# A change to a kernel

A Trainium2 kernel in Tile. Each change is traced through the code before it is run; then its result is given, and at the end why.

## The inputs

From the reference program:

~~~python
D_MODEL = 1024
BATCH = 1
SEQ = 256
DEPTH = 2
GRID_W = 64
CTX_LEN = 256
N_MIXERS = 3
N_LAYERS_A = (DEPTH + 2) // N_MIXERS
N_LAYERS_B = (DEPTH + 1) // N_MIXERS
N_LAYERS_C = DEPTH // N_MIXERS
N_MOD = 6
HEAD_DIM = 64
N_HEADS = D_MODEL // (2 * HEAD_DIM)
V_HEAD_DIM = 2 * HEAD_DIM
Q_BLOCK = 128
ROPE_THETA = 10000.0
D_FF = 4 * D_MODEL
HYENA_EMB_DIM = 33
HYENA_FILTER_ORDER = 64
HYENA_SHORT_WIDTH = 3
HYENA_DECAY_TARGET = 1e-2
HYENA_FAST_DECAY_PCT = 0.3
HYENA_SLOW_DECAY_PCT = 1.5
CONV_WIDTH = 31
NORM_EPS = 1e-6
LN_EPS = 1e-5
DEPTH_2 = 1
MIX = D_MODEL // 2
GM_CHUNK = 128
GM_GROUPS = 4
GM_GW = MIX // GM_GROUPS
CONV_WIDTH_2 = 4
LRU_BLOCKS = 8
LRU_BW = MIX // LRU_BLOCKS
LRU_C = 8.0
N_HEADS_2 = 8
HEAD_DIM_2 = MIX // N_HEADS_2
N_KV = 2
HPG = N_HEADS_2 // N_KV
CMP_LEN = 32
CMP_STRIDE = 16
SLC_LEN = 64
SLC_TOPN = 8
WIN = 512
NSA_Q = N_HEADS_2 * HEAD_DIM_2
NSA_KV = N_KV * HEAD_DIM_2
POOL_WINDOWS = (2, 4, 8, 16)
POOL_GROUPS = len(POOL_WINDOWS)
EPS = 1e-6
def setup_inputs(seed=0):
    out = dict(first_inputs(seed))
    for name, value in second_inputs(seed + 1).items():
        if name != "x":
            out[name + "_2"] = value
    return out
def setup_inputs(seed=0):
    import zlib
    import numpy as np
    out = dict(_drawn_inputs(seed))
    spreads = {}
    factors = {'hy_b_short': 2.827,
     'hy_b_out': 29.431,
     'gm_norm_g_2': 32.541,
     'gm_b_2': 27.744,
     'lru_ba_2': 64.0,
     'lru_bx_2': 51.35,
     'cmp_pe_2': 59.614,
     'pool_scale_2': 22.033,
     'router_b_group_2': 56.104,
     'router_b_expert_2': 42.949,
     'final_norm_g_2': 8.366,
     'attn_subln': 3.244,
     'hy_b_in': 4.776,
     'conv_b_2': 6.045,
     'lru_wa_2': 3.603,
     'norm2_g_2': 8.0}
    for name, (base, spread) in spreads.items():
        noise = np.random.default_rng([zlib.crc32(name.encode()), seed]).standard_normal(out[name].shape)
        drawn = base * np.exp(spread * noise) if base else spread * noise
        out[name] = jnp.asarray(drawn.astype(out[name].dtype))
    for name, factor in factors.items():
        out[name] = (out[name] * factor).astype(out[name].dtype)
    return out
~~~

## The kernel

This version passes the check below. Parts that the changes do not touch are left out, as marked.

~~~python
import math
from contextlib import ExitStack, nullcontext
from functools import partial
from itertools import chain, cycle
import numpy as np
import concourse.bass as bass
import concourse.tile as tile
from concourse import mybir
from concourse._compat import with_exitstack
F32 = mybir.dt.float32
F32R = mybir.dt.float32r
BF16 = mybir.dt.bfloat16
# ... lines 13 to 15 left out
AX = mybir.AxisListType
PSUM = bass.MemoryType.PSUM
D = 1024
S = 256
# ... lines 20 to 26 stand in the diff
    f64 = np.float64
    p = np.arange(128)
    t = np.arange(256)
    out = {}
# ... lines 31 to 38 left out
    th = 2 * np.pi / 512 * (k + 0.5)
    fwd = np.outer(t, th)
# ... lines 41 to 56 left out
    out["iota"] = np.broadcast_to(np.arange(1, 65)[None, :], (128, 64))
# ... lines 58 to 72 left out
    ww = (np.float32(2.0 * math.pi) * t.astype(np.float32) / np.float32(256)).astype(np.float32)
# ... lines 74 to 83 left out
    cols, at = [], {}
# ... lines 85 to 87 left out
        at[name] = (o, v.shape[1])
# ... lines 89 to 92 left out
class Scratch:
    def __init__(self, t, names):
        self.t, self.at = t, {n: [2 * i, 2 * i + 1] for i, n in enumerate(names)}
    def tile(self, shape, dtype, name):
        i = self.at[name].pop(0)
        self.at[name].append(i)
        return self.t[:, i * 512:i * 512 + 512]
class Kernel:
    def __init__(self, ctx, tc, a, cst, out, dbg=None):
        self.tc, self.nc, self.a, self.cst, self.out = tc, tc.nc, a, cst, out
        self.dbg = dbg or {}
        P = lambda name, bufs, **kw: ctx.enter_context(tc.tile_pool(name=name, bufs=bufs, **kw))
        self.cp = P("cp", 1)
        self.sp = P("sp", 4)
        self.raw_st = ExitStack()
        self.rawp = self.raw_st.enter_context(self.pool("rawp", 3, side="right"))
        self.half_st = ExitStack()
        self.hip = self.half_st.enter_context(self.pool("hip", 5))
        self.lop = self.half_st.enter_context(self.pool("lop", 5))
        self.acc = P("acc", 4, space=PSUM)
        self.psp = P("psp", 4, space=PSUM)
# ... lines 114 to 118 left out
    def pool(self, name, bufs=1, side=None):
        return self.tc.tile_pool(name=name, bufs=bufs, reuse_waits="tile", side=side)
    def ps(self):
        return self.psp.tile([128, 512], F32, name="ps")
    def ps2(self):
        return self.acc.tile([128, 512], F32, name="acc")
# ... lines 125 to 129 left out
        t = (pool or self.cp).tile([128, n], F32, name="c_" + name)
        (eng or self.nc.scalar).dma_start(t[0:p, :], self.cst[0:p, o:o + n])
        return t
    def bcast(self, ap1d_off, tensor, n):
        return bass.AP(tensor=tensor.tensor, offset=tensor.offset + ap1d_off, ap=[[0, 128], [1, n]])
    def raw_tile(self):
        return self.rawp.tile([128, 2048], F32, name="raw")
    def raw(self, src, b=None):
        t = self.raw_tile()
        n = src.shape[1] * (src.shape[2] if len(src.shape) == 3 else 1)
        v = t[:, 0:n]
        if len(src.shape) == 3:
            v = v.rearrange("p (a b) -> p a b", a=src.shape[1])
        self.nc.sync.dma_start(v, src)
        return t
    def split(self, hi, lo, src, scale=None, pin=lambda ins: ins):
        nc = self.nc
        if scale is None:
            pin(nc.scalar.activation(hi, src, AF.Copy))
            pin(nc.vector.tensor_sub(lo, src, hi.bitcast(F32)))
        else:
            nc.scalar.activation(hi, src, AF.Copy, scale=scale)
            nc.vector.scalar_tensor_tensor(lo, src, scale, hi.bitcast(F32), op0=ALU.mult, op1=ALU.subtract)
    def weight_parts(self, src, by, raw=None):
        raw = self.raw(src) if raw is None else raw
        a, b = src.shape[1], src.shape[2]
        rv = raw.rearrange("p (a b) -> p a b", a=a)
        def half(h, pin=lambda ins: ins):
            hi = self.hip.tile([128, 1024], F32R, name="whi")
            lo = self.lop.tile([128, 1024], F32R, name="wlo")
# ... lines 160 to 166 left out
            self.split(hv, lv, v, pin=pin)
            return hv, lv
        return [partial(half, h) for h in range(2)]
    def weight(self, src, by, raw=None):
        return [f() for f in self.weight_parts(src, by, raw)]
    def mm3(self, out, lh, ll, rh, rl, start, stop, **kw):
        m = self.nc.tensor.matmul
        m(out, lh, rh, start=start, stop=False, **kw)
        m(out, lh, rl, start=False, stop=False, **kw)
        m(out, ll, rh, start=False, stop=stop, **kw)
    def small(self, n, name, p=128):
        return self.sp.tile([128, n], F32, name=name)
    def rstd(self, ss, n, name, scale=1.0 / D, eps=1e-6):
        r = self.small(n, name + "_r")
        self.nc.gpsimd.tensor_scalar(r, ss, scale, eps, op0=ALU.mult, op1=ALU.add)
# ... lines 182 to 184 left out
    def evac(self, out, src):
        self.nc.scalar.activation(out, src, AF.Copy)
# ... lines 187 to 191 left out
    def setup(self):
# ... lines 193 to 197 left out
        ident = cp.tile([128, 128], F32, name="ident")
        nc.gpsimd.memset(ident, 1.0)
        nc.gpsimd.affine_select(ident, ident, pattern=[[1, 128]], base=0, channel_multiplier=-1,
                                compare_op=ALU.is_equal, fill=0.0)
# ... lines 202 to 214 left out
        self.ident = ident
        self.ones = cp.tile([128, 128], F32, name="ones")
# ... lines 217 to 220 left out
        th = cp.tile([16, 128], F32, name="cth")
        nc.scalar.activation(th, rc, AF.Tanh, scale=0.5)
        nc.vector.scalar_tensor_tensor(th, th, 1.0, rc, op0=ALU.add, op1=ALU.mult)
        nc.vector.tensor_scalar(th, th, 0.5, None, op0=ALU.mult)
        self.k0 = cp.tile([128, 128], F32, name="k0")
        self.k1 = cp.tile([128, 128], F32, name="k1")
        self.k2 = cp.tile([128, 128], F32, name="k2")
        pt = self.ps()
# ... lines 229 to 253 left out
    def mod_first(self, pool):
        nc, a = self.nc, self.a
        w = a["w_mod"][0].rearrange("(k p) n -> p k n", p=128)
        ps = [self.ps() for _ in range(3)]
        am = [pool.tile([128, 512], F32, name=f"am{i}") for i in range(2)]
        for kc in range(8):
            raw = self.raw(w[:, kc, 0:2048])
# ... lines 261 to 271 left out
        pt = self.ps()
# ... lines 273 to 280 left out
        pt = self.ps()
# ... lines 282 to 297 left out
    def mod_gen(self, l, j, gain=None, gate=None):
        nc, a = self.nc, self.a
        acc = self.gp.tile([128, D], F32, name="macc")
# ... lines 301 to 304 left out
            g = self.gp.tile([128, D], F32, name="gate")
            nc.sync.dma_start(g, self.bcast(l * D, gate, D))
        for k2 in range(4):
            raw = self.raw(w[:, 2 * k2:2 * k2 + 2, j * D:j * D + D])
# ... lines 309 to 352 left out
        for _ in range(n):
# ... lines 354 to 357 left out
        for _ in gen:
# ... lines 359 to 369 left out
    def norm_u(self, src, t, G, sh, hi, lo, col=0):
# ... lines 371 to 373 left out
    def norm_steps(self, src, t, G, sh, hi, lo, bank, pin, col=0):
# ... lines 375 to 377 left out
        def sq():
            junk = tr.tile([128, D], BF16, name="junku", bufs=2)
            ss = self.small(2, "ss")
# ... lines 381 to 387 left out
        def turn():
# ... lines 389 to 418 left out
    def passage(self, carry, G, sh, hi, lo, srcs, early):
        nc, tr, h = self.nc, self.tr, self.h
        acc, gate = carry
        halves = [x for s in srcs for x in self.weight_parts(s, "k")]
        ww = [x() for x in halves[:early]]
        pin = self.tc.keep_in_program_order
        ps, yg, r = {}, {}, {}
# ... lines 426 to 429 left out
        def post(t):
            junk = tr.tile([128, D], BF16, name="junk", bufs=2)
            yg[t] = tr.tile([128, D], F32, name="yg", bufs=2)
            ss = self.small(2, "ssp")
            for b in range(2):
                c = 1 - b
                pin(nc.scalar.activation(junk[:, b * 512:b * 512 + 512], acc[t][b], AF.Square, scale=1.0 / 32,
                                         accum_out=ss[:, b:b + 1]))
# ... lines 438 to 441 left out
        def cols(t, i):
            ts = slice(t * 128, t * 128 + 128)
            if i == 0:
                ps[t] = self.ps2()
            for kc in range(8):
                wh, wl = ww[2 * i + kc // 4]
                self.mm3(ps[t][:, i * 256:i * 256 + 256], hi[:, kc, ts], lo[:, kc, ts], wh[:, kc % 4, :], wl[:, kc % 4, :],
                         start=(i == 0 and kc == 0), stop=(kc == 7), skip_group_check=True)
# ... lines 450 to 458 left out
    def units(self, acc, us, first=False, last=False, tmajor=False, ts=(0, 1), hs=(0, 1)):
        order = [(i, t) for t in ts for i in range(len(us))] if tmajor else [(i, t) for i in range(len(us)) for t in ts]
        for i, t in order:
            hi, lo, wh, wl = us[i]
            cs = slice(t * 128, t * 128 + 128)
            for h in hs:
                ds = slice(h * 512, h * 512 + 512)
                self.mm3(acc[t][h], hi[:, cs], lo[:, cs], wh[:, ds], wl[:, ds],
                         start=(first and i == 0), stop=(last and i == len(us) - 1))
# ... lines 468 to 470 left out
    def proj_t(self, ps, w, hi, lo, cols=slice(0, 256)):
# ... lines 472 to 656 left out
        acc = self.new_acc()
# ... lines 658 to 665 left out
        gate = self.bg_until(0, 2)
        self.units(acc, self.unit2(oT[3], wo[:, 6:8, :]), last=True, tmajor=True)
        return acc, gate
    def mlp(self, l, carry, kfp=None):
# ... lines 670 to 672 left out
        with self.pool(f"mlp{l}", 2) as pool:
# ... lines 674 to 701 left out
            def stage_first():
                pair = [[pool.tile([128, 2, 256], F32R, name=n, bufs=3) for n in ("hhi", "hlo")] for _ in range(2)]
                turns = []
                for t, ps in enumerate(cols):
# ... lines 706 to 709 left out
                    def turn(t=t, s=s):
# ... lines 711 to 734 left out
            us = stage_out(14) + stage_out(15)
            gate = self.bg_until(l, 5)
# ... lines 737 to 744 left out
    def filters(self, pool, kf):
        nc, a, tc = self.nc, self.a, self.tc
        k2 = self.k2
# ... lines 748 to 752 left out
        wo = self.rawp.tile([128, 2048], F32, name="raw")
# ... lines 754 to 757 left out
        for i in range(3):
# ... lines 759 to 767 left out
            mid = float(np.float32(np.floor((2 * math.pi - hi_) * 2 ** 21) / 2 ** 21))
# ... lines 769 to 780 left out
        draw = self.rawp.tile([128, 2048], F32, name="raw")
# ... lines 782 to 784 left out
        for half in range(2):
            hf = pool.tile([128, 2, 512], F32, name="hf")
# ... lines 787 to 818 left out
    def hyena(self, carry, kf):
        nc, a = self.nc, self.a
        k1 = self.k1
        w = a["hy_w_in"][0].rearrange("(k p) n -> p k n", p=128)
        wo = a["hy_w_out"][0].rearrange("(k p) n -> p k n", p=128)
        with ExitStack() as st:
# ... lines 825 to 831 left out
            cols = self.passage(carry, self.bg_until(1, 1), self.mod[1, 0], uhi, ulo,
                                [w[:, :, part * D:part * D + 256] for part in (1, 2)], 1)
            self.dump("h1", self.h)
            dp = st.enter_context(self.pool("hyd"))
            tabs = {}
            def table(name):
                thi = dp.tile([128, 2, 2, 256], F32R, name=name + "hi")
                tlo = dp.tile([128, 2, 2, 256], F32R, name=name + "lo")
# ... lines 840 to 861 left out
            def vx(half):
                for c2 in range(2):
# ... lines 864 to 871 left out
                    def turn(zs=zs, cs=slice(c2 * 256, c2 * 256 + 256)):
# ... lines 873 to 879 left out
                    if cc == 0:
# ... lines 881 to 885 left out
                        def first(sb=sb, conv=conv, turn=turn):
# ... lines 887 to 897 left out
                    for part in (1, 2):
                        ww = self.weight(srcs[part - 1], "c")
# ... lines 900 to 906 left out
            def x0s(c2):
                ww = self.weight(w[:, :, c2 * 256:c2 * 256 + 256], "c")
# ... lines 909 to 914 left out
            def dft(half, m, y=None):
                thi, tlo = tabs["dft"]
# ... lines 917 to 935 left out
            def idft(half, y):
                thi, tlo = tabs["idft"]
# ... lines 938 to 971 left out
            acc = self.new_acc()
            for t in range(2):
                for h in range(2):
                    nc.tensor.matmul(acc[t][h], self.ones[32 * h:32 * h + 1, :], brow[32 * h:32 * h + 1, :],
                                     start=True, stop=False)
            for cc, pair in r0:
                self.units(acc, self.unit2(pair, wo[:, cc:cc + 2, :]))
            us = []
            for cc, pair in idft(1, y1):
                us += self.unit2(pair, wo[:, cc:cc + 2, :])
            self.units(acc, us, last=True, tmajor=True)
            gate = self.bg_until(1, 2)
        self.open_tr()
        return acc, gate
    def hybrid(self, carry):
        nc, a = self.nc, self.a
        k2 = self.k2
# ... lines 989 to 991 left out
        with ExitStack() as st:
            pool = st.enter_context(self.pool("hb"))
            uhi, ulo = [self.up.tile([128, 8, 256], F32R, name="raw", bufs=2) for _ in range(2)]
            vps = self.passage(carry, k2[:, 0:8], None, uhi, ulo, [w[:, :, c:c + 256] for c in (512, 768)], 1)
            self.dump("h3", self.h)
# ... lines 997 to 1003 stand in the diff
            s_gm = ExitStack()
            gmp = s_gm.enter_context(self.pool("gm"))
            gm = self.gmlp(gmp, wp, ys[0], vps)
            next(gm)
            s_pl = ExitStack()
            plp = s_pl.enter_context(self.pool("pl"))
            plw = s_pl.enter_context(self.pool("plw", 2))
            pl = self.pool_mixer(plp, plw, ys[3])
            s_nsa = ExitStack()
            np_ = s_nsa.enter_context(self.pool("nsa", side="right"))
            nw = s_nsa.enter_context(self.pool("nsaw", 2, side="right"))
            qT, kv = self.nsa_in(np_)
            nsa = self.side(self.nsa(np_, nw, ys[2], qT, kv))
# ... lines 1017 to 1022 left out
            mp = s_mg.enter_context(self.pool("mg"))
            mg = mp.tile([128, 4, 512], F32, name="merged")
            s_lru = ExitStack()
            lp = s_lru.enter_context(self.pool("lru"))
            lw = s_lru.enter_context(self.pool("lruw", 2))
            lru = self.lru(lp, lw, ys[1])
            for n, b in enumerate((3, 0, 1, 2)):
                if b == 1:
# ... lines 1031 to 1034 left out
                    self.pre = self.raw_st.enter_context(self.pool("pre", NPRE, side="right"))
                for dp in range(4):
                    ps = self.hproj(3864 + b * D + dp * 256)
                    th = mp.tile([128, 512], F32, name="mgth", bufs=2)
                    nc.scalar.activation(th, ps, AF.Tanh, scale=0.5)
                    if dp % 2 == 0:
                        wbr = self.weight(wb[b][:, :, dp * 256:dp * 256 + 512], "c")
                    if n >= 2:
                        self.moe_prefetch(PRE[n - 2][dp])
                    pb = self.ps()
                    yh, yl = ys[b]
                    wh, wl = wbr[dp % 2]
                    for i in range(2):
                        for k in range(4):
                            cs = slice(i * 128, i * 128 + 128)
                            self.mm3(pb[:, i * 256:i * 256 + 256], wh[:, k, cs], wl[:, k, cs],
                                     yh[:, k, :], yl[:, k, :], start=(k == 0), stop=(k == 3))
                    self.tick()
                    if n == 0:
                        nc.vector.scalar_tensor_tensor(mg[:, dp], th, 1.0, pb, op0=ALU.add, op1=ALU.mult)
                    else:
                        nc.vector.scalar_tensor_tensor(th, th, 1.0, pb, op0=ALU.add, op1=ALU.mult)
                        nc.vector.tensor_add(mg[:, dp], mg[:, dp], th)
                    if n == 3:
                        mh, ml = (y[:, 2 * (dp % 2):2 * (dp % 2) + 2, :] for y in ys[3])
# ... lines 1060 to 1074 stand in the diff
                junk = mp.tile([128, 512], F32, name="mgth", bufs=2)
                self.units(acc, us, last=True, ts=(t,), hs=(h,))
                for f in todo:
                    f()
                todo = self.router_in(acc[t][h], t, h, hT, junk)
# ... lines 1080 to 1082 left out
        return acc
    def hproj(self, col):
        w, uhi, ulo = self.hb
        ww = self.weight(w[:, :, col:col + 256], "c")
        ps = self.ps()
        for i in range(2):
            self.proj_t(ps[:, i * 256:i * 256 + 256], ww[i], uhi, ulo)
            self.tick()
        return ps
    def gelu2(self, out, ps, wp):
# ... lines 1093 to 1097 left out
        nc.scalar.activation(s, s, AF.Tanh, scale=GELU_C)
        nc.vector.scalar_tensor_tensor(out, s, 1.0, ps, op0=ALU.add, op1=ALU.mult)
    def flat_split(self, y, sl, src, scale=None):
        hi, lo = (t[:, sl, :].rearrange("p a b -> p (a b)") for t in y)
        self.split(hi, lo, src, scale)
    def nsa_in(self, pool):
# ... lines 1104 to 1106 left out
        ps = [self.ps() for _ in range(2)]
        for k4 in range(2):
            raw = self.raw(w[:, 4 * k4:4 * k4 + 4, 2048:2560])
            for h in range(2):
                whi = self.hip.tile([128, 1024], F32R, name="whi")
                wlo = self.lop.tile([128, 1024], F32R, name="wlo")
                for k in range(2):
                    ks = slice(k * 512, k * 512 + 512)
# ... lines 1115 to 1134 left out
    def nsa(self, pool, wp, y, qT, kv):
        nc, a = self.nc, self.a
        w, uhi, ulo = self.hb
        ident = self.ident
# ... lines 1139 to 1141 left out
        src = a["cmp_pe_2"][0].rearrange("c l d -> (c l) d")
# ... lines 1143 to 1153 left out
        pt = self.ps()
# ... lines 1155 to 1159 left out
        for c in range(2):
            w1 = self.rawp.tile([128, 2048], F32, name="raw")
# ... lines 1162 to 1165 left out
            kk = []
# ... lines 1167 to 1181 left out
        hid = pool.tile([32, 128], F32, name="hid")
        hv = hps[0:32, 0:128]
        nc.scalar.activation(hid, hv, AF.Square)
        nc.vector.tensor_scalar(hid, hid, 0.044715, 1.0, op0=ALU.mult, op1=ALU.add)
        nc.vector.tensor_mul(hid, hid, hv)
        nc.scalar.activation(hid, hid, AF.Tanh, scale=GELU_C)
        nc.vector.scalar_tensor_tensor(hid, hid, 1.0, hv, op0=ALU.add, op1=ALU.mult)
# ... lines 1189 to 1197 left out
        pt = self.ps()
# ... lines 1199 to 1215 left out
        pt = self.ps()
# ... lines 1217 to 1292 left out
        def turn(es):
# ... lines 1294 to 1303 left out
        def values(c, g, eT):
# ... lines 1305 to 1311 left out
            hs = slice((j % 2) * 64, (j % 2) * 64 + 64)
# ... lines 1313 to 1321 left out
        us = [(c, g) for c in range(4) for g in range(2)]
# ... lines 1323 to 1338 left out
    def lru(self, pool, wp, y):
        nc, a = self.nc, self.a
        k2 = self.k2
# ... lines 1342 to 1427 left out
    def gmlp(self, pool, wp, y, vps):
# ... lines 1429 to 1432 left out
        gb = pool.tile([128, 4, 128], F32, name="gb")
# ... lines 1434 to 1440 left out
        def rest():
            ss = self.small(2, "vss")
# ... lines 1443 to 1446 left out
            pt = self.psp.tile([128, 4, 128], F32, name="ps")
# ... lines 1448 to 1479 left out
    def pool_mixer(self, pool, wp, y):
        nc, a = self.nc, self.a
        k2 = self.k2
# ... lines 1483 to 1485 left out
        Z = 16
        xs = []
        def rest():
            for g in range(4):
                x = xs[g]
                cur = x
                for k in range(g + 1):
                    d = 1 << k
                    nxt = wp.tile([128, Z + 256], F32, name="pls", bufs=3)
                    nc.vector.tensor_add(nxt[:, d:], cur[:, d:], cur[:, 0:Z + 256 - d])
                    if k < g:
                        nc.vector.memset(nxt[:, 0:d], 0.0)
                    cur = nxt
# ... lines 1499 to 1504 left out
                self.split(y[0][:, g, :], y[1][:, g, :], pt[:, 0:256], scale=k2[:, 40 + g:41 + g])
                yield
        for c2 in range(2):
            ps = self.hproj(3352 + c2 * 256)
            for i in range(2):
                x = pool.tile([128, Z + 256], F32, name=f"plx{2 * c2 + i}")
                nc.gpsimd.memset(x[:, 0:Z], 0.0)
                nc.scalar.activation(x[:, Z:], ps[:, i * 256:i * 256 + 256], AF.Copy)
                xs.append(x)
        return self.side(rest())
    def moe_prefetch(self, n):
        w = self.moe_weights(0)
        srcs = [w[i][:, :, 1024 * j:1024 * j + 1024] for i in range(2) for j in range(4)]
        w = self.moe_weights(2)
        srcs += [w[i][:, :, 1024 * j:1024 * j + 1024] for i in range(2) for j in range(4)]
        for _ in range(n):
            if len(self.fetched) < NPRE + 3:
                t = (self.pre if len(self.fetched) < NPRE else self.hby).tile([128, 2048], F32, name="raw")
                self.fetched.append(self.raw2(srcs[len(self.fetched)], t))
# ... lines 1524 to 1534 stand in the diff
        nc, a = self.nc, self.a
        self.wr = wr = self.up.tile([128, 8, 20], F32, name="wr")
        nc.scalar.dma_start(wr[:, :, 0:4], a["router_w_group_2"][0].rearrange("(k p) n -> p k n", p=128))
        nc.scalar.dma_start(wr[:, :, 4:20], a["router_w_expert_2"][0].rearrange("(k p) n -> p k n", p=128))
        self.br = br = self.up.tile([128, 20], F32, name="br")
        nc.scalar.dma_start(br[:, 0:4], self.bcast(0, a["router_b_group_2"], 4))
        nc.scalar.dma_start(br[:, 4:20], self.bcast(0, a["router_b_expert_2"], 16))
        nc.vector.tensor_mul(wr, wr, self.k2[:, 48:56, None].to_broadcast([128, 8, 20]))
        self.g2 = self.cp.tile([128, 8], F32, name="g2")
        nc.scalar.dma_start(self.g2, a["norm2_g_2"][0].rearrange("(p k) -> p k", k=8))
        self.lg = self.cp.tile([128, 2, 20], F32, name="r_lg")
        at = {"tri_lt": self.r1, "iota": self.r2[:, 0:64], "rank": self.r0[:, 0:36]}
        for n, dst in at.items():
            nc.scalar.dma_start(dst, self.c_dram(n))
        self.tri, self.iota, self.rank = at.values()
        self.rms = []
    def router_in(self, y, t, half, hT, junk):
        nc = self.nc
        h = self.h[:, t, half * 512:half * 512 + 512]
        if half == 0:
            self.ss = self.small(2, "ss")
# ... lines 1556 to 1563 stand in the diff
        hv = hT[:, 4 * half:4 * half + 4, t * 128:t * 128 + 128]
        if t and half:
            self.turned = nc.vector.tensor_copy(hv, pt.rearrange("p (a b) -> p a b", a=4))
        else:
            self.evac(hv, pt.rearrange("p (a b) -> p a b", a=4))
        if half:
# ... lines 1570 to 1575 stand in the diff
                nc.tensor.matmul(pr, hv[:, i, :], self.wr[:, 4 * half + i, :], start=(half == 0 and i == 0),
                                 stop=(half == 1 and i == 3))
        def norm():
            nc.vector.scalar_tensor_tensor(self.lg[:, t], pr, self.rms[t], self.br, op0=ALU.mult, op1=ALU.add)
        return [logits, norm] if half else [logits]
    def moe_weights(self, e):
        a = self.a
        return [a["moe_w_gate_2"][0, e:e + 2].rearrange("e (p k) n -> p e (k n)", p=128),
                a["moe_w_up_2"][0, e:e + 2].rearrange("e (p k) n -> p e (k n)", p=128),
                a["moe_w_down_2"][0, e:e + 2].rearrange("e (k p) n -> p e k n", p=128)]
# ... lines 1586 to 1613 stand in the diff
        buf = wp.tile([128, 512], F32, name="th", bufs=1)
        d = buf[:, 0:160].rearrange("p (s i j) -> p s i j", s=10, i=4)
        rk, ex, top = (buf[:, o:o + 40].rearrange("p (s e) -> p s e", s=10) for o in (160, 200, 240))
        V.tensor_tensor(d, X[:, :, None, :].to_broadcast([128, 10, 4, 4]), X[:, :, :, None].to_broadcast([128, 10, 4, 4]),
                        op=ALU.subtract)
        d16 = d.rearrange("p s i j -> p s (i j)")
        V.tensor_tensor(d16, d16, rank[:, None, 0:16].to_broadcast([128, 10, 16]), op=ALU.is_gt)
        V.tensor_reduce(rk, d, axis=AX.X, op=ALU.add)
        r4 = rk.rearrange("p (t s) e -> p t s e", t=2)
        go = px.tile([128, 2, 4], F32, name="r_go")
# ... lines 1624 to 1641 stand in the diff
        V.tensor_reduce(m, X, axis=AX.X, op=ALU.max)
        V.tensor_sub(ex, X, m[:, :, None].to_broadcast([128, 10, 4]))
        nc.scalar.activation(ex, ex, AF.Exp)
        V.tensor_mul(ex, ex, top)
        V.tensor_reduce(sm, ex, axis=AX.X, op=ALU.add)
        V.reciprocal(sm, sm)
        s5 = sm.rearrange("p (t s) -> p t s", t=2)
        V.tensor_mul(go, go, s5[:, :, 1:5])
        V.tensor_mul(go, go, s5[:, :, 0:1].to_broadcast([128, 2, 4]))
        V.tensor_mul(comb.rearrange("p t (g e) -> p t g e", g=4),
                     ex.rearrange("p (t s) e -> p t s e", t=2)[:, :, 1:5, :], gb)
        pn = self.ps()
        nc.tensor.matmul(pn[:, 0:16], self.ones, sel[:, 0], start=True, stop=False)
        nc.tensor.matmul(pn[:, 0:16], self.ones, sel[:, 1], start=False, stop=True)
        mxc = T("mxc")[:, 0:1]
        V.tensor_reduce(mxc, pn[:, 0:16], axis=AX.X, op=ALU.max)
        over = pool.tile([128, 1], I32, name="over")
# ... lines 1659 to 1702 stand in the diff
        with tc.If(rv > 0):
            with tc.For_i(0, 16, 1) as e:
                wg, wu = [a[n][0, bass.ds(e, 1)].rearrange("o (p k) n -> p (o k) n", p=128)
                          for n in ("moe_w_gate_2", "moe_w_up_2")]
                wd = a["moe_w_down_2"][0, bass.ds(e, 1)].rearrange("o (k p) n -> p (o k) n", p=128)
                for off in (64, 192):
# ... lines 1709 to 1756 stand in the diff
                if j:
# ... lines 1758 to 1797 stand in the diff
                nc.scalar.activation(th, ps, AF.Tanh, scale=0.5)
                nc.vector.scalar_tensor_tensor(th, th, 1.0, ps, op0=ALU.add, op1=ALU.mult)
        nc.vector.tensor_mul(th, th, gu[1])
        return th
    def moe_turn(self, th, hT):
        nc = self.nc
        pt = self.ps()
        for f in range(4):
            fs = slice(f * 128, f * 128 + 128)
            nc.tensor.transpose(pt[:, fs], th[:, fs], self.ident)
        self.evac(hT, pt)
        return hT.rearrange("p (a b) -> p a b", a=4)
    def moe_down(self, wp, hT, PT, cw, w, yacc):
        nc = self.nc
        ps = [self.ps() for _ in range(2)]
        for k in range(4):
            ww = w(k)
            for h in range(2):
                for e in range(2):
                    nc.tensor.matmul(ps[h][64 * e:64 * e + 64, :], hT[:, k, 64 * e:64 * e + 64],
                                     ww[e][:, h * 512:h * 512 + 512], start=(k == 0), stop=(k == 3), skip_group_check=True)
        for h in range(2):
            self.moe_add(wp, ps[h], h, PT, cw, yacc)
    def moe_add(self, wp, ps, h, PT, cw, yacc):
        nc = self.nc
        yh = wp.tile([128, 512], F32R, name="yeh")
        yl = wp.tile([128, 512], F32R, name="yel")
        self.split(yh, yl, ps, scale=cw)
        for t in range(2):
            lt = PT[:, t * 128:t * 128 + 128]
            nc.tensor.matmul(yacc[t][h], lt, yh, start=False, stop=True, skip_group_check=True)
            nc.tensor.matmul(yacc[t][h], lt, yl, start=False, stop=True, skip_group_check=True)
    def final(self, yacc, h, x, ss, g, wp):
        nc = self.nc
        for t in range(2):
# ... lines 1833 to 1839 stand in the diff
            o = self.out[0].rearrange("(t p) d -> p t d", p=128)
            for t in range(2):
                r = ss[:, 2 + t:3 + t]
# ... lines 1843 to 1853 stand in the diff
            self.gp = gp
            carry = self.layer0()
            self.setup_late()
            with self.pool("kfp") as kfp:
                self.open_tr()
                carry, kf = self.mlp(0, carry, kfp)
# ... lines 1860 to 1867 stand in the diff
    Kernel(ctx, tc, a, cst, out, dbg).build()
_INS = ['x', 'c', 'ctx', 'c_ctx', 'w_mod', 'b_mod', 'norm_mix_pre', 'norm_mix_post', 'norm_mlp_pre', 'norm_mlp_post',
        'w_mlp_in', 'w_mlp_out', 'attn_w_qkv', 'attn_w_out', 'attn_lambda', 'attn_subln', 'hy_w_in', 'hy_b_in',
# ... lines 1871 to 1875 left out
        'final_norm_g_2']
def kernel(**inputs):
# ... lines 1878 to 1887 left out
    out = nc.dram_tensor("out", (1, S, D), F32, kind="ExternalOutput").ap()
# ... lines 1889 to 1892 left out
~~~

## The check

Each version is built for the chip and then run in the instruction-level simulator with its race detector on. The run must end, and the outputs must be finite and agree with the reference within bounds. A version can fail by a data race, a semaphore race, a deadlock, NaN or inf, wrong values, a read of memory that it has not written, or a refusal by the build. The simulator fills memory that was never written with NaN and refuses most reads of bytes that still belong to an earlier tile. Tile gives a tile its slot at its first write; tiles of one tag take their slots in the order in which the code first writes them, while other ready work may be reordered; a deadlock over slots is found when the kernel is built. The race detector takes semaphore waits and drains, with what follows from them, as order. Queue order serves between TensorE's matmuls and transposes, except in the row-tile case below; on another engine it does not order a compute instruction's write after an earlier compute instruction's read, whatever the distance. It also counts as data races, when nothing orders them, two engines on one PSUM bank and 32-partition quadrant, reads included; two matmuls from different row tiles of one tiling mode into one bank and quadrant; and two Pool instructions in which different Q7 cores both read or both write the same 16 partitions, the cores being counted from each operand's start partition. A wait on an engine's compute instruction covers its earlier compute instructions. Most reads of SBUF or PSUM bytes last written under another tensor's name are refused, padding included.

## Change 1, to the kernel above

~~~diff
--- before.py
+++ after.py
@@ -20,7 +20,6 @@
 NEG = -1e30
 BG = (1, 1)
 NPRE = 7
-PAD = 72
 PRE = (2, 2, 2, 1), (1, 0, 1, 1)
 GELU_C = math.sqrt(2.0 / math.pi)
 def _host_consts():
@@ -997,7 +996,7 @@
             self.hby = self.raw_st.enter_context(self.pool("hby", 3, side="right"))
             self.gw = wp = Scratch(self.hby.tile([128, 2048], F32, name="raw"), ("g0", "g1"))
             ys = {b: self.hby.tile([128, 2, 4, 256], F32R, name="raw") for b in (0, 1)}
-            ys.update({b: pool.tile([128, 2, 4, 256], F32R, name=f"yb{b}") for b in (3, 2)})
+            ys.update({b: pool.tile([128, 2, 4, 256], F32R, name=f"yb{b}") for b in (2, 3)})
             ys = {b: (y[:, 0], y[:, 1]) for b, y in ys.items()}
             self.hb = (w, uhi, ulo)
             self.router_load()
@@ -1060,15 +1059,14 @@
                         self.split(mh.rearrange("p a b -> p (a b)"), ml.rearrange("p a b -> p (a b)"), mg[:, dp], scale=0.5)
                         if dp == 0:
                             acc = self.new_acc()
-                            for t in range(2):
-                                for h in range(2):
-                                    nc.tensor.matmul(acc[t][h], self.ident, self.h[:, t, h * 512:h * 512 + 512],
-                                                     start=True, stop=False)
                             us = []
                         us = us + self.unit2((mh, ml), wo[:, 2 * dp:2 * dp + 2, :])
                         if dp < 2:
-                            self.units(acc, us)
+                            self.units(acc, us, first=(dp == 0))
                             us = []
+                        elif dp == 2:
+                            self.units(acc, us[:1])
+                            us = us[1:]
             hT = mg.rearrange("p a (b c) -> p (a b) c", b=2)
             todo = []
             for t, h in ((0, 0), (0, 1), (1, 0), (1, 1)):
@@ -1524,11 +1522,18 @@
     def raw2(self, src, t=None):
         if t is None:
             p = next(self.ring)
-            t = p.tile([128, 2048], F32, name="raw", **({"bufs": 2} if p is self.up else {})) if p is not None else self.h.rearrange("p t d -> p (t d)")
-        if src is None:
+            if p is self.hip:
+                t = [q.tile([128, 1024], F32, name=n) for q, n in ((self.hip, "whi"), (self.lop, "wlo"))]
+            else:
+                t = p.tile([128, 2048], F32, name="raw", **({"bufs": 2} if p is self.up else {}))
+        if isinstance(t, list):
+            if src is not None:
+                for i in range(2):
+                    self.nc.sync.dma_start(t[i], src[:, i])
             return t
-        self.nc.sync.dma_start(t.rearrange("p (e n) -> p e n", e=2), src)
-        return t
+        if src is not None:
+            self.nc.sync.dma_start(t.rearrange("p (e n) -> p e n", e=2), src)
+        return [t[:, 0:1024], t[:, 1024:2048]]
     def fetch(self, src):
         return self.fetched.pop(0) if self.fetched else self.raw2(src)
     def router_load(self):
@@ -1556,8 +1561,8 @@
             if t == 0:
                 self.pr = self.ps()
         ss = self.ss
-        self.evac(h, y)
-        nc.vector.tensor_tensor_reduce(junk, y, h, 1.0, 0.0, ALU.mult, ALU.add, accum_out=ss[:, half:half + 1])
+        nc.vector.tensor_add(h, y, h)
+        nc.vector.tensor_tensor_reduce(junk, h, h, 1.0, 0.0, ALU.mult, ALU.add, accum_out=ss[:, half:half + 1])
         pt = self.ps()
         for i in range(4):
             nc.tensor.transpose(pt[:, i * 128:i * 128 + 128], h[:, i * 128:i * 128 + 128], self.ident)
@@ -1570,6 +1575,7 @@
             m = self.small(1, "sm")
             nc.gpsimd.tensor_tensor(m, ss[:, 0:1], ss[:, 1:2], op=ALU.add)
             self.rms.append(self.rstd(m, 1, "rs"))
+        self.evac(y, h)
         pr = self.pr[:, t * 20:t * 20 + 20]
         def logits():
             for i in range(4):
@@ -1586,28 +1592,21 @@
     def moe(self, yacc):
         nc, a, tc = self.nc, self.a, self.tc
         st = ExitStack()
+        post = st.enter_context(self.pool("post"))
         px = pool = st.enter_context(self.pool("moe"))
         wp = st.enter_context(self.pool("moew", 2))
-        thi = pool.tile([128, 2, D], F32R, name="thi")
-        tlo = pool.tile([128, 2, D], F32R, name="tlo")
-        xt = [pool.tile([128, 2048], F32, name="xe")]
-        pool.tile([128, PAD], F32, name="pad")
-        post = [st.enter_context(self.pool(f"post{i}")) for i in range(4)]
-        first = [post[1]] + [self.rawp] * 3 + [self.up] * 2 + [post[0], post[2], None, post[3]]
-        loop = [self.pre] * NPRE + [self.hby] * 3 + [post[1]] + [self.rawp] * 3 + [post[0], post[2], None, post[3]]
-        self.ring = chain(first, cycle(loop))
+        first = [self.hip] * 2 + [self.rawp] * 2 + [self.up] * 2
+        last = [self.rawp, post] + [self.hip] * 3
+        loop = [self.pre] * NPRE + [self.hby] * 3 + first[:-1] + last
+        self.ring = chain(first + last, cycle(loop))
+        xt = [pool.tile([128, 1024], F32, name=f"xe{i}") for i in range(2)]
         tri, iota, rank, lg = self.tri, self.iota, self.rank, self.lg
         sel = pool.tile([128, 2, 16], F32, name="sel")
         comb = pool.tile([128, 2, 16], F32, name="comb")
         slot = pool.tile([128, 2, 16], F32, name="slot")
         V = nc.vector
-        self.moe_t = (thi, tlo, iota)
-        def unit(t):
-            for h in range(2):
-                hs = slice(h * 512, h * 512 + 512)
-                self.split(thi[:, t, hs], tlo[:, t, hs], yacc[t][h], scale=self.rms[t])
-        with tc.issue_after(self.turned.ins):
-            unit(0)
+        for t in range(2):
+            nc.scalar.activation(self.h[:, t], self.h[:, t], AF.Copy, scale=self.rms[t])
         T = lambda n, *s: px.tile([128, 10] + list(s), F32, name="r_" + n)
         X = lg.rearrange("p t (s e) -> p (t s) e", e=4)
         m, sm = T("m"), T("sm")
@@ -1624,18 +1623,19 @@
         t4 = top.rearrange("p (t s) e -> p t s e", t=2)
         V.tensor_scalar(go, r4[:, :, 0, :], 0.5, None, op0=ALU.is_lt)
         gb = go[:, :, :, None].to_broadcast([128, 2, 4, 4])
-        last = V.scalar_tensor_tensor(sel.rearrange("p t (g e) -> p t g e", g=4), r4[:, :, 1:5, :], 1.5, gb,
-                                      op0=ALU.is_lt, op1=ALU.mult)
-        with tc.issue_after(last.ins):
-            unit(1)
+        V.scalar_tensor_tensor(sel.rearrange("p t (g e) -> p t g e", g=4), r4[:, :, 1:5, :], 1.5, gb,
+                               op0=ALU.is_lt, op1=ALU.mult)
         pn = self.ps()
         nc.tensor.matmul(pn[:, 0:32], tri, sel.rearrange("p t n -> p (t n)"), start=True, stop=False, skip_group_check=True)
         nc.tensor.matmul(pn[:, 16:32], self.ones, sel[:, 0], start=False, stop=True, skip_group_check=True)
         sf = slot.rearrange("p t n -> p (t n)")
         V.scalar_tensor_tensor(sf, pn[:, 0:32], 1.0, sel.rearrange("p t n -> p (t n)"), op0=ALU.add, op1=ALU.mult)
         cols = lambda x, e, n: [x[:, :, i:i + 1] for i in range(e, e + n)]
-        gather = lambda e, p: self.moe_gather(wp, p, slot[:, :, e:e + 4], cols(comb, e, 4))
-        nxt = gather(0, xt[0])
+        gather = lambda e, p, **kw: self.moe_gather(wp, p, slot[:, :, e:e + 2], cols(comb, e, 2), **kw)
+        pair = self.fetch
+        gate = self.ps()
+        w = self.moe_weights(0)[0]
+        nxt = gather(0, xt[0], mid=lambda x, j: self.moe_part(gate, x, j, pair(w[:, :, 1024 * j:1024 * j + 1024])))
         turn = nxt.pop()
         V.tensor_tensor(t4, r4, rank[:, 16:36].rearrange("p (s e) -> p s e", s=5)[:, None].to_broadcast([128, 2, 5, 4]),
                         op=ALU.is_lt)
@@ -1659,44 +1659,41 @@
         V.tensor_scalar(over, mxc, 64.5, None, op0=ALU.is_gt)
         self.dump("comb", comb)
         self.dump("slot", slot)
-        halves = lambda t: [t[:, 0:1024], t[:, 1024:2048]]
-        pair = lambda src: halves(self.fetch(src))
         for e in range(0, 16, 2):
             w = self.moe_weights(e)
-            if e % 4 == 0:
-                xs = nxt
-            i = e % 4 // 2
+            xs = nxt
             if e == 14:
-                spare = xt[0]
-                nc.scalar.dma_start(spare[0:1, 1536:2048], a["final_norm_g_2"][None, 0:512])
-                nc.scalar.dma_start(spare[32:33, 1536:2048], a["final_norm_g_2"][None, 512:1024])
+                fg = xt[0]
                 for h in range(2):
-                    ps = self.ps()
-                    nc.tensor.matmul(ps, self.ones[32 * h:32 * h + 1, :], spare[32 * h:32 * h + 1, 1536:2048], start=True, stop=True)
-                    self.evac(spare[:, 512 + h * 512:1024 + h * 512], ps)
+                    nc.scalar.dma_start(fg[32 * h:32 * h + 1, 0:512], a["final_norm_g_2"][None, h * 512:h * 512 + 512])
+                ps = [self.ps() for _ in range(2)]
+                for h in range(2):
+                    nc.tensor.matmul(ps[h], self.ones[32 * h:32 * h + 1, :], fg[32 * h:32 * h + 1, 0:512], start=True, stop=True)
+                for h in range(2):
+                    self.evac(fg[:, h * 512:h * 512 + 512], ps[h])
             down = lambda: self.moe_down(wl, hid, *way, lambda k: pair(v[2][:, :, k, :]), yacc)
             if e == 14:
                 down()
-            th = self.moe_up(wp, xs[0], i, lambda n, j: pair(w[n][:, :, 1024 * j:1024 * j + 1024]))
+            th = self.moe_up(wp, xs[0], lambda n, j: pair(w[n][:, :, 1024 * j:1024 * j + 1024]), gate)
+            gate = None
             if turn:
                 turn()
                 turn = None
             if e == 2:
-                xt.append(self.up.tile([128, 2048], F32, name="raw", bufs=2))
                 wl = Scratch(self.up.tile([128, 2048], F32R, name="raw", bufs=2), ("yeh", "yel"))
-            if e % 4 == 2 and e < 14:
-                nxt = gather(e + 2, xt[e % 8 < 4])
+            if e < 14:
+                nxt = gather(e + 2, xt[e % 4 == 0])
                 nxt.pop()()
             if 0 < e < 14:
                 down()
-            hid = self.moe_turn(th, wp.tile([128, 512], F32, name="hT") if e < 14 else spare[:, 0:512])
-            way, v = (xs[1][i], xs[2][i]), w
+            hid = self.moe_turn(th, wp.tile([128, 512], F32, name="hT"))
+            way, v = xs[1:3], w
         out = []
         for h in range(2):
             for j in range(2):
                 t = self.raw2(None)
                 for k in range(2):
-                    nc.sync.dma_start(t[:, k * 1024:k * 1024 + 1024].rearrange("p (e n) -> p e n", e=2),
+                    nc.sync.dma_start(t[k].rearrange("p (e n) -> p e n", e=2),
                                       w[2][:, :, 2 * j + k, h * 512:h * 512 + 512])
                 out.append(t)
         rv = nc.values_load(over[0:1, 0:1], min_val=0, max_val=1)
@@ -1709,48 +1706,49 @@
                     x, PT, CW, turn = self.moe_gather(wp, xt[1], slot[:, :, 0:1], cols(comb, 0, 1) * 2, (off, off + 64))
                     turn()
                     two = lambda src: [self.raw(src)[:, 0:1024]] * 2
-                    th = self.moe_up(wp, x, 0, lambda n, j: two((wg, wu)[n][:, 2 * j:2 * j + 2, :]))
+                    th = self.moe_up(wp, x, lambda n, j: two((wg, wu)[n][:, 2 * j:2 * j + 2, :]))
                     hf = self.moe_turn(th, wp.tile([128, 512], F32, name="hT"))
-                    self.moe_down(wl, hf, PT[0], CW[0], lambda k: two(wd[:, k:k + 1, :]), yacc)
+                    self.moe_down(wl, hf, PT, CW, lambda k: two(wd[:, k:k + 1, :]), yacc)
                 for x in (slot, comb):
                     nxt = wp.tile([128, 512], F32, name="th", bufs=1)[:, 0:32].rearrange("p (t n) -> p t n", t=2)
                     nc.vector.tensor_copy(nxt, x)
                     nc.vector.tensor_copy(x[:, :, 0:15], nxt[:, :, 1:16])
         ss = self.small(4, "sso")
-        y = self.raw2(None).rearrange("p (t d) -> p t d", t=2)
+        y = self.raw2(None)
         for h in range(2):
             ps = self.ps()
             for k in range(4):
                 for e in range(2):
-                    o = (k % 2) * 1024 + e * 512
-                    nc.tensor.matmul(ps[64 * e:64 * e + 64, :], hid[:, k, 64 * e:64 * e + 64], out[2 * h + k // 2][:, o:o + 512],
+                    nc.tensor.matmul(ps[64 * e:64 * e + 64, :], hid[:, k, 64 * e:64 * e + 64],
+                                     out[2 * h + k // 2][k % 2][:, e * 512:e * 512 + 512],
                                      start=(k == 0), stop=(k == 3), skip_group_check=True)
-            self.moe_add(wl, ps, h, xs[1][1], xs[2][1], yacc)
-            self.final(yacc, h, y, ss, spare[:, 512 + h * 512:1024 + h * 512], wp)
+            self.moe_add(wl, ps, h, *way, yacc)
+            self.final(yacc, h, y, ss, fg[:, h * 512:h * 512 + 512], wp)
         st.close()
-    def moe_gather(self, wp, x, slots, combs, offs=None):
+    def moe_gather(self, wp, x, slots, combs, offs=None, mid=None):
         nc = self.nc
-        thi, tlo, iota = self.moe_t[0:3]
-        n = len(combs)
-        P = wp.tile([128, 2, n, 64], F32R, name="P")
+        iota = self.iota
+        P = wp.tile([128, 2, 2, 64], F32, name="P")
         if offs:
             for t in range(2):
-                for i in range(n):
+                for i in range(2):
                     nc.vector.tensor_scalar(P[:, t, i, :], iota, float(offs[i]), slots[:, t], op0=ALU.add, op1=ALU.is_equal)
         else:
             for t in range(2):
-                nc.vector.tensor_tensor(P[:, t], iota[:, None, :].to_broadcast([128, n, 64]),
-                                        slots[:, t, :, None].to_broadcast([128, n, 64]), op=ALU.is_equal)
-        x = x[:, 0:n * 512].rearrange("p (k n s) -> p k n s", k=8, n=n)
-        for k2 in range(4):
-            pt = self.psp.tile([128, 2, n, 64], F32, name="ps")
+                nc.vector.tensor_tensor(P[:, t], iota[:, None, :].to_broadcast([128, 2, 64]),
+                                        slots[:, t, :, None].to_broadcast([128, 2, 64]), op=ALU.is_equal)
+        x = x.rearrange("p (k n) -> p k n", k=8)
+        for k2 in range(5 if mid else 4):
+            if mid and k2 > 1:
+                mid(x, k2 - 2)
+            if k2 == 4:
+                mid(x, 3)
+                break
+            pt = self.psp.tile([128, 2, 128], F32, name="ps")
             for j in range(2):
                 k = 2 * k2 + j
-                m = 0
                 for t in range(2):
-                    for src in (thi, tlo):
-                        nc.tensor.matmul(pt[:, j], src[:, t, k:D:8], P[:, t], start=(m == 0), stop=(m == 3))
-                        m += 1
+                    nc.tensor.matmul(pt[:, j], self.h[:, t, k:D:8], P[:, t], start=(t == 0), stop=(t == 1))
             for j in range(2):
                 k = 2 * k2 + j
                 g = self.g2[:, k:k + 1]
@@ -1758,40 +1756,39 @@
                     nc.vector.tensor_scalar(x[:, k], pt[:, j], g, None, op0=ALU.mult)
                 else:
                     nc.scalar.activation(x[:, k], pt[:, j], AF.Copy, scale=g)
-        PT, CW = [], []
+        if offs:
+            pT = wp.tile([128, 2, 2, 64], F32R, name="P").rearrange("p a b c -> p (a b c)")
+            cw = self.small(1, "ssp")
+        else:
+            pT = wp.tile([128, 256], F32R, name="PT", bufs=3)
+            cw = self.sp.tile([128, 1], F32, name="cw", bufs=3)
         def turn():
-            for i in range(0, n, 2):
-                pt = self.ps()
-                Pf = P.bitcast(F32)
+            pt = self.ps()
+            for t in range(2):
+                nc.tensor.transpose(pt[:, t * 128:t * 128 + 128], P[:, t].rearrange("p a b -> p (a b)"), self.ident)
+            for j in range(2):
                 for t in range(2):
-                    nc.tensor.transpose(pt[:, t * 128:t * 128 + 128], Pf[:, t, i:i + 2].rearrange("p a b -> p (a b)"),
-                                        self.ident)
-                for j in range(2):
-                    for t in range(2):
-                        nc.tensor.matmul(pt[64 * j:64 * j + 64, 256:257], Pf[:, t, i + j], combs[i + j][:, t],
-                                         start=(t == 0), stop=(t == 1), skip_group_check=True)
-                if offs:
-                    pT = wp.tile([128, 2, 2, 64], F32R, name="P").rearrange("p a b c -> p (a b c)")
-                else:
-                    pT = wp.tile([128, 256], F32R, name="PT", bufs=4)
-                nc.scalar.activation(pT, pt[:, 0:256], AF.Copy)
-                cw = self.small(1, "ssp") if offs else self.sp.tile([128, 1], F32, name="cw", bufs=4)
-                nc.vector.tensor_scalar(cw, pt[:, 256:257], 0.5, None, op0=ALU.mult)
-                PT.append(pT)
-                CW.append(cw)
-        return [x, PT, CW, turn]
-    def moe_up(self, wp, x, i, w):
+                    nc.tensor.matmul(pt[64 * j:64 * j + 64, 256:257], P[:, t, j], combs[j][:, t],
+                                     start=(t == 0), stop=(t == 1), skip_group_check=True)
+            nc.scalar.activation(pT, pt[:, 0:256], AF.Copy)
+            nc.vector.tensor_scalar(cw, pt[:, 256:257], 0.5, None, op0=ALU.mult)
+        return [x, pT, cw, turn]
+    def moe_part(self, ps, x, j, ww):
+        for kk in range(2):
+            k = 2 * j + kk
+            for e in range(2):
+                self.nc.tensor.matmul(ps[64 * e:64 * e + 64, :], x[:, k, 64 * e:64 * e + 64], ww[e][:, kk * 512:kk * 512 + 512],
+                                      start=(k == 0), stop=(k == 7), skip_group_check=True)
+    def moe_up(self, wp, x, w, gate=None):
         nc = self.nc
         gu = []
         for n in range(2):
-            ps = self.ps()
-            for j in range(4):
-                ww = w(n, j)
-                for kk in range(2):
-                    k = 2 * j + kk
-                    for e in range(2):
-                        nc.tensor.matmul(ps[64 * e:64 * e + 64, :], x[:, k, 2 * i + e, :], ww[e][:, kk * 512:kk * 512 + 512],
-                                         start=(k == 0), stop=(k == 7), skip_group_check=True)
+            if n or gate is None:
+                ps = self.ps()
+                for j in range(4):
+                    self.moe_part(ps, x, j, w(n, j))
+            else:
+                ps = gate
             gu.append(ps)
             if n == 0:
                 th = wp.tile([128, 512], F32, name="th", bufs=1)
@@ -1833,7 +1830,7 @@
             junk = wp.tile([128, 512], F32, name="hT")
             nc.scalar.activation(junk, yacc[t][h], AF.Square, scale=1.0 / 32, accum_out=ss[:, 2 * h + t:2 * h + t + 1])
         for t in range(2):
-            nc.vector.tensor_mul(x[:, t, h * 512:h * 512 + 512], yacc[t][h], g)
+            nc.vector.tensor_mul(x[t][:, h * 512:h * 512 + 512], yacc[t][h], g)
         if h == 0:
             nc.gpsimd.tensor_scalar(ss[:, 0:2], ss[:, 0:2], 1e-6, None, op0=ALU.add)
         if h:
@@ -1843,11 +1840,11 @@
                 nc.gpsimd.tensor_tensor(r, r, ss[:, t:t + 1], op=ALU.add)
                 nc.gpsimd.tensor_tensor(r, r, self.mhalf[:, 0:1], op=ALU.pow)
                 if t:
-                    nc.scalar.activation(x[:, t], x[:, t], AF.Copy, scale=r)
-                    nc.scalar.dma_start(o[:, t], x[:, t])
+                    nc.scalar.activation(x[t], x[t], AF.Copy, scale=r)
+                    nc.scalar.dma_start(o[:, t], x[t])
                 else:
-                    nc.vector.tensor_scalar(x[:, t], x[:, t], r, None, op0=ALU.mult)
-                    nc.sync.dma_start(o[:, t], x[:, t])
+                    nc.vector.tensor_scalar(x[t], x[t], r, None, op0=ALU.mult)
+                    nc.sync.dma_start(o[:, t], x[t])
     def build(self):
         self.setup()
         with self.pool("gp", 2) as gp:
@@ -1860,8 +1857,8 @@
                 carry = self.hyena(carry, kf)
             carry, _ = self.mlp(1, carry)
         yacc = self.hybrid(carry)
+        self.moe(yacc)
         self.half_st.close()
-        self.moe(yacc)
         self.raw_st.close()
 @with_exitstack
 def tile_kernel(ctx, tc, a, cst, out, dbg=None):
~~~

### Trace

1. Hunks in order.
- `PAD` and the `pad` tile go.
- `yb2`, `yb3` swap declaration order.
- The identity seed of `acc` goes; `units` gets `first=(dp == 0)`; at `dp == 2` one unit is issued early.
- `raw2` returns a pair; a `hip` entry takes F32 tiles under tags `whi`, `wlo`.
- `router_in`: `h = y + h` on VectorE, squares from `h, h`, new `self.evac(y, h)` into `acc`.
- `moe`: `thi`, `tlo`, four post pools go; one `post`; new ring; `xe0`, `xe1`; `self.h` scaled in place.
- `unit(1)` goes; gather of 2 experts; `gate = self.ps()` filled through `mid`.
- Loop: `fg = xt[0]`, a gather on every trip, `hid` always tag `hT`.
- Fallback loop and tail take `PT`, `CW` unindexed.
- `moe_gather`: F32 `P`, reads `self.h`, tags `PT` and `cw` at 3 slots; `moe_part` split out.
- `final` indexes `x[t]`.
- `half_st.close()` moves after `moe`.

2. Accumulation start. `units(acc, us, first=True)` sets `start=(first and i == 0)` for each `t`, `h`, and each `acc[t][h]` is its own bank. Later calls accumulate, and `last=True, ts=(t,), hs=(h,)` closes each group. After dp 2 and 3, `us` holds the remaining three units, assuming `unit2` yields two; that helper is left out.

3. Does `moe_add` add onto the value that ScalarE put in `acc`? `self.evac(y, h)` writes h, the residual plus y, and `moe_add` uses `start=False`. The Trainium skill, "PSUM — Partial Sum Buffer", states that ScalarE writes leave the written-bits alone and that a later matmul accumulates where a matmul set the bit. It warns that a seed is lost where a first matmul left the bit clear. Here the `mm3` matmuls write all 128 partitions × 512 columns, so every bit is set, and no later `start=True` targets pool `acc`. The write is F32. The seed is kept.

4. `router_in` operands. `tensor_add(h, y, h)` has one PSUM input; the reduce has two SBUF inputs at partition 0. `evac(y, h)` writes `y` after VectorE's read and reads `h` after VectorE's write, both tracked tile accesses. The in-place scale `activation(self.h[:, t], self.h[:, t], AF.Copy, scale=self.rms[t])` is traced after the transposes and evacs that read `h`. It yields rms × h, which `thi + tlo` held before. `Copy` with a pointer scale on SBUF input is a legal ScalarE form.

5. First gather with `mid`, `range(5)`. k2=0 writes x[0:2] and k2=1 writes x[2:4]. k2=2 runs `mid(x, 0)`, reading k 0, 1, then writes x[4:6]. k2=3 runs `mid(x, 1)`, then writes x[6:8]. At k2=4 the first `if` runs `mid(x, 2)` and the second `mid(x, 3)`. All eight k are read once, each after its write.

6. Tag `ps`, 4 slots, around `gate`. First writes: `pn`, pt0, pt1, `gate`, pt2, pt3, second `pn`, up `ps`, `turn`'s `pt`. `gate` lives until the tanh product in `moe_up`, which needs only pt2 and pt3 of the later tiles. The others each have readers that depend on earlier tiles only. Gate quadrants 0–1 and 2–3 start separately at k=0. In `pt`, group j=0 stops before j=1 starts, so clearing the bits loses no partial sum. At e=14 both `ps[h]` are live together with room for two more.

7. Order of weights. `fetch` pops prefetched tiles in the order gate(0) j0..3, up(0) j0..3, gate(2) j0..1; `NPRE + 3 = 10`, and `PRE` sums to 7 + 3 = 10. Consumption is `mid` (gate 0), `moe_up` n=1 at e=0 (n=0 is skipped since `gate` is given), then gate(2). `moe_prefetch` now stores the pair that `raw2` returns, and `pair = self.fetch` expects that.

8. Ring and slots. `first + last` has 11 entries; `loop` has 7 + 3 + 5 + 5 = 20, with `hip` 5, `rawp` 3, `up` 1, `post` 1. These match 5 slots of `hip` and `lop`, 3 of `rawp`, and 2 of `up` less `wl`. Draws in the loop: 8 × 12 fetches, less 10 prefetched, less the last 4 downs, give 82. At e=2 ring entries 0..5 serve gate j2, j3 and up j0..3, so the two `up` entries are up j2, j3. `wl` then takes an `up` slot; its first write is in `moe_add` during `down()`, after `moe_up` has read up j2. From then `up` has one ring slot, reused every 20 draws.

9. Tail. After 82 draws the cycle stands at (82 − 11) mod 20 = 11. The `out` tiles take entries 11..14: `hip`, `rawp`, `rawp`, `up`; `y` takes 15: `rawp`. The `If` body calls `self.raw`, tag `raw` of `rawp`: two slots are held by `out`, one is free. Each `two(...)` tile is read by its matmuls before the next is written, so one slot suffices. `y` is first written in `final`, after the block.

10. Tags live across the `If`. `hT` (2 slots): `hid` of e=14 is held to the tail; `hf` takes the other, and each `hf` is freed by `moe_down`. In `final`, `junk` also has one slot at h=0, and each junk is released after its single write. `P` (2 slots): the gather's `P` and `pT` are both live; the next `P` waits for the older `P`, whose readers are done in `turn()`. A smaller F32R and F32 mix under one tag changes nothing, both being 1 KiB. `th` (1 slot) is freed by `moe_turn`.

11. `PT`, `cw` at 3 slots. PT(e+2) is written on trip e, and PT(e−2) is read by `down()` later on that trip; PT(e) is live. That is three, and PT(e−4) was read on trip e−2, earlier in program order. At e=14, `way` holds PT(12) for `down()`, then PT(14) for the tail.

12. `xt` parity. gather(0) writes `xt[0]`; e=0 writes `xt[1]`; e=2 writes `xt[0]`; e=12 has `12 % 4 == 0` and writes `xt[1]`. So x(14) is `xt[1]`, and `fg = xt[0]` holds x(12), already read. The DMAs write partitions 0 and 32, columns 0:512; both matmuls are traced before the evacs that overwrite them. The two row tiles go to separate `ps[h]` tiles, so they share no bank. The fallback writes `xt[1]` only, leaving `fg` intact.

13. New operand forms. `self.h[:, t, k:D:8]` is an F32 stationary [128, 128] with an F32 moving `P[:, t]` of 128 columns. The stride steps inside the partition row. The transpose of F32 `P` needs no bitcast. The combs `cols(comb, e, 2)` are read in `turn`, after `comb` is written.

14. Space, bytes per partition in `moe`. Removed: `thi`, `tlo` 16384; `xe` 8192; `pad` 288; three used post pools 24576; `P` 2048; `PT` 1024; total 52512. Added: `hip`, `lop` 40960; `post` 8192; `xe0`, `xe1` 8192; total 57344. A naive growth is 4832, but the old pools could reuse the freed 40960 of `hip` and `lop`, and `self.h` served as a ring tile. The absolute total cannot be formed; pools `up` and `cp` are partly left out. Closing `half_st` after `st.close()` while `up` exists depends on lines left out. The `yb` swap alters only placement.

15. Weighing. No printed line yields a fault that is certain or possible on some schedule. The riskiest new access is accumulation onto the ScalarE-written `acc`, closed by `start=(first and i == 0)` followed by full-bank matmul writes. The open risks are SBUF space, about 4.7 KiB up, and pool closing order. The forecast is a pass.

Verdict before the run: it passes the check (chance of passing: 66 in 100).

### Result

The version deadlocked.

~~~text
DeadlockException: Deadlock detected!
Tile raw_12538 (needed by I-12480, BassTileConditionalBlock from kernel.py::1700) is waiting for a slot of tag 'raw' (without tag= or offset=, a tile's tag is its name) of pool 'rawp' (bufs=3); only 2 of that tag's slots are held (by raw_12457, raw_12460), but this control-flow block can't start until as many are free as its body uses.
If the tiles on a line above must be live at the same time, raise bufs= for their tag or give some of them another tag.
  line 1886, in kernel: with tile.TileContext(nc) as tc:
~~~

## Trying a fix

The conditional block needs raw_12538 in 'rawp', 3 slots of tag 'raw'. Two are held, by raw_12457 and raw_12460, and the block waits until its body's slots are free before starting. The ring makes 82 draws: (82 − 11) mod 20 = 11, so `out` takes positions 11 to 14: hip, rawp, rawp, up. These tiles are read only after the `If`, whose body draws `raw` repeatedly, so all three slots are wanted. Step 9 wrongly counted one as enough. The new `loop` order set this off. The same slip affects `hT`: `hid` of e=14 now holds one of two slots across the block, while the body makes two `hf` tiles. A repair must leave every slot the body uses free. Placing all five hip entries at positions 10 to 14, and sharing one `hT` tile between both offsets, needs no space.

~~~diff
--- before.py
+++ after.py
@@ -1598,5 +1598,5 @@
         first = [self.hip] * 2 + [self.rawp] * 2 + [self.up] * 2
         last = [self.rawp, post] + [self.hip] * 3
-        loop = [self.pre] * NPRE + [self.hby] * 3 + first[:-1] + last
+        loop = [self.pre] * NPRE + [self.hby] * 3 + [self.hip] * 5 + first[2:-1] + last[:2]
         self.ring = chain(first + last, cycle(loop))
         xt = [pool.tile([128, 1024], F32, name=f"xe{i}") for i in range(2)]
@@ -1703,4 +1703,5 @@
                           for n in ("moe_w_gate_2", "moe_w_up_2")]
                 wd = a["moe_w_down_2"][0, bass.ds(e, 1)].rearrange("o (k p) n -> p (o k) n", p=128)
+                hb = wp.tile([128, 512], F32, name="hT")
                 for off in (64, 192):
                     x, PT, CW, turn = self.moe_gather(wp, xt[1], slot[:, :, 0:1], cols(comb, 0, 1) * 2, (off, off + 64))
@@ -1708,5 +1709,5 @@
                     two = lambda src: [self.raw(src)[:, 0:1024]] * 2
                     th = self.moe_up(wp, x, lambda n, j: two((wg, wu)[n][:, 2 * j:2 * j + 2, :]))
-                    hf = self.moe_turn(th, wp.tile([128, 512], F32, name="hT"))
+                    hf = self.moe_turn(th, hb)
                     self.moe_down(wl, hf, PT, CW, lambda k: two(wd[:, k:k + 1, :]), yacc)
                 for x in (slot, comb):
~~~

The loop keeps 20 entries, and `out` takes four of the five hip and lop pairs, which the block never uses. `y` falls on position 15, rawp, first written after the block. One `hT` tile in the body fits beside `hid`. Slot totals and bytes stay unchanged. The remaining risks are another tag live across the block and a race fault that this deadlock hid; a pass is more likely than not. Chance of passing: 72 in 100.

The patched version passed the check.

The pass confirms that freeing `rawp` together with sharing `hb` clears the deadlock; the patched version was not run on a chip. No run tested either part alone, so the `hT` part is not proven needed. The patch cures the fault for the check. It gives up the ring's spacing of the `hip` entries and a separate `hf` tile per offset. For the `hT` part alone, giving the last `hid` its own tag would also leave both `hT` slots to the block, but it takes another 2 KiB per partition and no run tested it.

## Why change 1 failed

The message gives the rule that decides the case: this control-flow block cannot start until as many slots of the tag are free as its body uses. The kernel before the change has the same `self.raw(src)` in the block, but its ring stood at (82 − 10) mod 18 = 0. So `out` came from `pre`, and no `rawp` slot was held across the `tc.If`.

On a chip. The build stops while the instructions are being ordered, so no program exists and nothing reaches a chip.

The trace in hindsight. Step 9 counted the ring correctly, then closed wrongly: "Each `two(...)` tile is read by its matmuls before the next is written, so one slot suffices." It assumed that a `tc.If` body takes slots tile by tile, as straight-line code does. The printed code showed 24 tiles of the tag inside one trip of the block's loop.

Step 10 made the same assumption for `hT` ("`hf` takes the other"). The diff removed `else spare[:, 0:512]`, which had kept the last `hid` off that tag. The patched version mends this too, but no run shows it as a fault by itself.

Step 14 says "three used post pools 24576". The old ring uses all four: 32768. Removed is 60704 against 57344 added, a fall of 3360 bytes, so step 15's "about 4.7 KiB up" is false. Its "No printed line yields a fault" falls with step 9. Step 1's "a gather on every trip" is also inexact: `if e < 14` leaves the last trip without one.

To carry over. When a change alters which pool or tag supplies tiles that are written before a `tc.If` block and read after it, count for each tag used inside the block the slots held across it, before and after the change. Where the block does not use the tiles held across it, compare the free slots with the slots that the whole body uses, which are never more than the tag's `bufs`, not with one tile at a time.
